# A change to a kernel

A Trainium2 kernel in Tile. Each change is traced through the code before it is run; then its result is given, and at the end why.

## The inputs

From the reference program:

~~~python
D_MODEL = 1024
BATCH = 1
SEQ = 512
DEPTH = 2
D_FF = 2816
N_SUB = 3
W_A = D_MODEL // 2
W_B = D_MODEL // 2
H_A = 8
DH_A = W_A // H_A
G_B = 8
DG_B = W_B // G_B
CONV_A = 4
CONV_B = 31
LRU_C = 8.0
W_C = D_MODEL
H_C = 8
DH_C = W_C // H_C
CHUNK = 128
EPS = 1e-6
kernel_name = "hybrid_rglru_conformer_gmlp_block"
_first_inputs = setup_inputs
_narrow_inputs = setup_inputs
~~~

The reference program's inputs, by name, type and shape:

~~~text
x: float32 [1, 512, 1024]
c: float32 [1, 1024]
ada_w: float32 [2, 1024, 9216]
ada_b: float32 [2, 9216]
norm_pre: float32 [2, 3, 1024]
norm_post: float32 [2, 3, 1024]
ffn_w13: float32 [2, 2, 1024, 5632]
ffn_w2: float32 [2, 2, 2816, 1024]
ab_w_in: float32 [1, 1024, 2048]
a_conv_w: float32 [1, 4, 512]
a_conv_b: float32 [1, 512]
a_gate_w: float32 [1, 8, 64, 128]
a_gate_b: float32 [1, 8, 128]
a_lam: float32 [1, 512]
b_conv_w: float32 [1, 31, 512]
b_conv_b: float32 [1, 512]
b_norm_g: float32 [1, 512]
b_norm_b: float32 [1, 512]
ab_w_out: float32 [1, 1024, 1024]
c_w_in: float32 [1, 1024, 2048]
c_b_in: float32 [1, 2048]
c_norm_g: float32 [1, 1024]
c_norm_b: float32 [1, 1024]
c_w_s: float32 [1, 8, 128, 128]
c_b_s: float32 [1, 8, 128]
c_w_out: float32 [1, 1024, 1024]
~~~

## The kernel

This version passes the check below. Parts that the changes do not touch are left out, as marked.

~~~python
from contextlib import ExitStack
import concourse.bass as bass
import concourse.tile as tile
from concourse import mybir
from concourse._compat import with_exitstack
F32 = mybir.dt.float32
F32R = mybir.dt.float32r
I32 = mybir.dt.int32
AF = mybir.ActivationFunctionType
ALU = mybir.AluOpType
ADD, SUB, MUL, MAX, MIN = ALU.add, ALU.subtract, ALU.mult, ALU.max, ALU.min
P = 128
D = 1024
T = 512
KT = D // P
DFF = 2816
CHUNKS = ((0, 7), (7, 14), (14, 22))
NPAIR = 22
EPS = 1e-6
NTAIL = 7
MTAIL = 6
PRE = 2
HPOOL = 4
TMP = 4
TMPH = 6
CP = 2
NPE = 8
NPOOL = 12
PUMP = 9
NPART = 3
AT1 = (0, 1, 5)
AT2 = (0, 2, 6)
HALVES = ((0, 256), (256, 512))
_VEC = [
    ("ada_b", 144), ("pre", 48), ("post", 48), ("acw", 16), ("acb", 4), ("lam", 4), ("gbr", 4), ("gbi", 4),
    ("bcw", 124), ("bcb", 4), ("bng", 4), ("bnb", 4), ("cbu", 8), ("cng", 8), ("cnb", 8),
]
_OFF = {}
# ... lines 39 to 42 left out
NVEC = _n
@with_exitstack
def trunk_kernel(ctx: ExitStack, tc: tile.TileContext, a: dict, out: bass.AP):
    nc = tc.nc
    V, S, PE, G = nc.vector, nc.scalar, nc.tensor, nc.gpsimd
    cst = ctx.enter_context(tc.tile_pool(name="cst", bufs=1))
    sb = ctx.enter_context(tc.tile_pool(name="sb", bufs=1))
    ps = ctx.enter_context(tc.tile_pool(name="ps", bufs=1, space=bass.MemoryType.PSUM))
    uid = [0]
    def nm(base):
        uid[0] += 1
        return f"{base}_{uid[0]}"
    def t_tmp(w=T):
        if w == 256:
            return sb.tile([P, w], F32, tag="tmph", bufs=TMPH, name=nm("tmph"))
        return sb.tile([P, w], F32, tag="tmp", bufs=TMP, name=nm("tmp"))
    def t_small(w):
        return sb.tile([P, w], F32, tag=f"small{w}", bufs=6, name=nm("sm"))
    def t_hid(dt=F32):
        return sb.tile([P, T], dt, tag="hid", bufs=16, name=nm("hid"))
    def t_y():
        return sb.tile([P, T], F32, tag="y", bufs=8, name=nm("y"))
    def t_raw():
        return sb.tile([P, 1024], F32, tag="raw", bufs=4, name=nm("raw"))
    def t_mm(shape=(P, T)):
        return ps.tile(list(shape), F32, tag="mm", bufs=6, name=nm("mm"))
    def t_st():
        return ps.tile([P, T], F32, tag="st", bufs=2, name=nm("st"))
    cb = cst.tile([P, D], F32, name="cb")
    nc.sync.dma_start(cb, a["c"].partition_broadcast(P))
    vec = cst.tile([P, NVEC], F32, name="vec")
    nc.sync.dma_start(vec, a["vec"])
    def vc(name, i=0, w=None):
        o, n = _OFF[name]
        return vec[:, o + i : o + i + (n - i if w is None else w)]
    ones = cst.tile([P, P], F32, name="ones")
    V.memset(ones, 1.0)
    ident = cst.tile([P, P], F32, name="ident")
    G.affine_select(
        out=ident, in_=ones, pattern=[[-1, P]], compare_op=ALU.is_equal, fill=0.0, base=0, channel_multiplier=1
    )
    th0 = t_raw()
    S.activation(th0, cb, AF.Tanh, scale=0.5)
    V.scalar_tensor_tensor(cb, th0, 1.0, cb, op0=ADD, op1=MUL)
    V.tensor_scalar(cb, cb, 0.5, None, op0=MUL)
    modc = cst.tile([P, 144], F32, name="modc")
    drv = cst.tile([P, 144], F32, name="drv")
    def dcol(ph, typ, f, w=1):
        o = ph * 24 + typ * 8 + f
        return drv[:, o : o + w]
    def ada_block(ph, typ, f):
        i = ph * 24 + typ * 8 + f
        w = t_raw()
        nc.sync.dma_start(w, a["ada_w"][i])
        V.scalar_tensor_tensor(w, w, 1.0, cb, op0=MUL, op1=MUL, accum_out=modc[:, i : i + 1])
    def ada_fin(ph, typ, f, w):
        i = ph * 24 + typ * 8 + f
        m = modc[:, i : i + w]
        d = dcol(ph, typ, f, w)
        n = ph * 8 + f
        if typ == 0:
            V.tensor_tensor(d, m, vc("ada_b", i, w), op=ADD)
            return
        V.tensor_tensor(m, m, vc("ada_b", i, w), op=ADD)
        V.scalar_tensor_tensor(d, m, 1.0, vc("pre" if typ == 1 else "post", n, w), op0=ADD, op1=MUL)
        if typ == 2 and ph % 3 != 1:
            V.tensor_scalar(d, d, 0.5, None, op0=MUL)
    def ada_jobs(ph, typs):
        jobs = []
        for typ in typs:
            for f in range(KT):
                def job(typ=typ, f=f):
                    ada_block(ph, typ, f)
                    if f == KT - 1:
                        ada_fin(ph, typ, 0, KT)
                jobs.append(job)
        return jobs
    bg = []
    def run_bg(n=1):
        for _ in range(n):
            if bg:
                bg.pop(0)()
    def load_w(src, cols, eng=V):
        raw = t_raw()
        nc.sync.dma_start(raw[:, :cols], src)
        wh = sb.tile([P, 1024], F32R, tag="wh", bufs=8, name=nm("wh"))
        wl = sb.tile([P, 1024], F32R, tag="wl", bufs=8, name=nm("wl"))
        S.activation(wh[:, :cols], raw[:, :cols], AF.Copy)
        eng.tensor_tensor(wl[:, :cols], raw[:, :cols], wh[:, :cols].bitcast(F32), op=SUB)
        return wh, wl
    def split(hi, lo, src, scale=None):
        if scale is None:
            S.activation(hi, src, AF.Copy)
            V.tensor_tensor(lo, src, hi.bitcast(F32), op=SUB)
        else:
            S.activation(hi, src, AF.Copy, scale=scale)
            V.scalar_tensor_tensor(lo, src, scale, hi.bitcast(F32), op0=MUL, op1=SUB)
    def mm3(o, w, c0, hi, lo, start, stop, shared=False):
        wh, wl = w[0][:, c0 : c0 + P], w[1][:, c0 : c0 + P]
        PE.matmul(o, lhsT=wl, rhs=hi, start=start, stop=False, skip_group_check=shared)
        PE.matmul(o, lhsT=wh, rhs=hi, start=False, stop=False, skip_group_check=shared)
        PE.matmul(o, lhsT=wh, rhs=lo, start=False, stop=stop, skip_group_check=shared)
    def rsqrt(src, scale):
        w = src.shape[1]
        v, y, q = t_small(w), t_small(w), t_small(w)
        V.tensor_scalar(v, src, scale, EPS, op0=MUL, op1=ADD)
        V.tensor_scalar(y.bitcast(I32), v.bitcast(I32), -0.5, float(0x5F3759DF), op0=MUL, op1=ADD)
        V.tensor_scalar(v, v, -0.5, None, op0=MUL)
        for _ in range(3):
            if w <= 2:
                for i in range(w):
                    c = slice(i, i + 1)
                    V.tensor_scalar(q[:, c], y[:, c], y[:, c], v[:, c], op0=MUL, op1=MUL)
                for i in range(w):
                    c = slice(i, i + 1)
                    V.tensor_scalar(y[:, c], q[:, c], 1.5, y[:, c], op0=ADD, op1=MUL)
            else:
                V.tensor_tensor(q, y, y, op=MUL)
                V.tensor_tensor(q, q, v, op=MUL)
                V.scalar_tensor_tensor(y, q, 1.5, y, op0=ADD, op1=MUL)
        return y
    def rms_stat(acc, w):
        n = w // P
        st = t_st()
        for i in range(n):
            PE.matmul(st[:, i : i + 1], lhsT=acc[:, i * P : (i + 1) * P], rhs=ones[:, 0:1], start=True, stop=True)
        return rsqrt(st[:, :n], 1.0 / D)
    def rms_bcast(y):
        n = y.shape[1]
        bc = t_st()
        for i in range(n):
            PE.matmul(
                bc[:, i * P : (i + 1) * P], lhsT=y[:, i : i + 1].to_broadcast([P, P]), rhs=ident, start=True, stop=True
            )
        return bc[:, : n * P]
    xs = [cst.tile([P, T], F32, name=f"x{f}") for f in range(KT)]
    hh = [cst.tile([P, T], F32R, name=f"hh{f}") for f in range(KT)]
    hl = [cst.tile([P, T], F32R, name=f"hl{f}") for f in range(KT)]
    for f in range(KT):
        nc.sync.dma_start(xs[f], a["x"][f])
    class SumSq:
        def __init__(self, w):
            self.w = w
            self.acc = None
        def add(self, src):
            if self.acc is None:
                self.acc = t_tmp(T) if self.w == T else sb.tile([P, 256], F32, tag="acc", bufs=3, name=nm("acc"))
                S.activation(self.acc, src, AF.Square)
                return
            t = t_tmp(self.w)
            S.activation(t, src, AF.Square)
            G.tensor_tensor(self.acc, self.acc, t, op=ADD)
    def pre_h(ph, f, bc, lo, hi):
        t = t_tmp(hi - lo)
        V.scalar_tensor_tensor(t, xs[f][:, lo:hi], dcol(ph, 1, f), bc, op0=MUL, op1=MUL)
        S.activation(hh[f][:, lo:hi], t, AF.Identity, bias=dcol(ph, 0, f))
        V.scalar_tensor_tensor(
            hl[f][:, lo:hi], t, dcol(ph, 0, f), hh[f][:, lo:hi].bitcast(F32), op0=ADD, op1=SUB
        )
    def chain(ph, ys, ssq, lo, hi, last):
        y = rms_stat(ssq.acc, hi - lo)
        yield
        bc = rms_bcast(y)
        sq = SumSq(hi - lo)
        for f in range(KT):
            t = t_tmp(hi - lo)
            V.scalar_tensor_tensor(t, ys[f][:, lo:hi], dcol(ph, 2, f), bc, op0=MUL, op1=MUL)
            V.tensor_tensor(xs[f][:, lo:hi], xs[f][:, lo:hi], t, op=ADD)
            if last:
                nc.sync.dma_start(out[f * P : (f + 1) * P, lo:hi], xs[f][:, lo:hi])
            else:
                sq.add(xs[f][:, lo:hi])
        if last:
            return
        yield
        y = rms_stat(sq.acc, hi - lo)
        yield
        bc = rms_bcast(y)
        for f in range(KT):
            pre_h(ph + 1, f, bc, lo, hi)
    def weave(steps, gen, at):
        for n, step in enumerate(steps):
            step()
            for _ in range(at.count(n)):
                next(gen, None)
        for _ in gen:
            pass
    class PairHead:
        def __init__(self, src, evac):
            self.src, self.evac_pair = src, evac
            self.w = {}
            self.banks = {}
        def units(self, ks):
            for k in ks:
                self.w[k] = load_w(self.src[k], 768, G if k < HPOOL else V)
        def alloc(self, lo, hi):
            if hi - lo == T:
                prs = [(t_mm(), t_mm()) for _ in range(3)]
                self.banks[lo] = [(g[:, :], u[:, :]) for g, u in prs]
                return False
            prs = [t_mm((P, 2, 256)) for _ in range(3)]
            self.banks[lo] = [(t[:, 0, :], t[:, 1, :]) for t in prs]
            return True
        def mm_k(self, k, lo, hi, shared):
            for p in range(3):
                for s in range(2):
                    mm3(
                        self.banks[lo][p][s], self.w[k], (2 * p + s) * P, hh[k][:, lo:hi], hl[k][:, lo:hi],
                        start=(k == 0 and not (shared and s == 1)), stop=(k == KT - 1), shared=shared,
                    )
        def mm(self, lo, hi):
            shared = self.alloc(lo, hi)
            return [lambda k=k: self.mm_k(k, lo, hi, shared) for k in range(KT)]
        def evac(self, lo, hi):
            for p in range(3):
                self.evac_pair(p, *self.banks[lo][p], lo, hi)
    class FFN:
        def __init__(self, ph, n):
            self.ph = ph
            self.r, self.w2 = a[f"w13r{n}"], [a[f"w2{c}{n}"] for c in range(3)]
            self.hid = {}
            self.head = PairHead(a[f"w13h{n}"], self.evac)
        def evac(self, j, g, u, lo, hi):
            if j not in self.hid:
                self.hid[j] = (t_hid(F32R), t_hid(F32R))
            h, l = self.hid[j]
            t = t_tmp(hi - lo)
            S.activation(t, g, AF.Tanh, scale=0.5)
            V.scalar_tensor_tensor(t, t, 1.0, g, op0=ADD, op1=MUL)
            V.scalar_tensor_tensor(t, t, 0.5, u, op0=MUL, op1=MUL)
            split(h[:, lo:hi], l[:, lo:hi], t)
        def pair(self, j):
            wg = load_w(self.r[2 * (j - 3)], 1024)
            g = t_mm()
            for k in range(KT):
                mm3(g, wg, k * P, hh[k], hl[k], k == 0, k == KT - 1)
            run_bg()
            wu = load_w(self.r[2 * (j - 3) + 1], 1024)
            u = t_mm()
            for k in range(KT):
                mm3(u, wu, k * P, hh[k], hl[k], k == 0, k == KT - 1)
            self.evac(j, g, u, 0, T)
            run_bg()
        def down(self, c, f, w, lo, hi):
            j0, j1 = CHUNKS[c]
            o = t_mm((P, hi - lo))
            for j in range(j0, j1):
                h, l = self.hid[j]
                mm3(o, w, (j - j0) * P, h[:, lo:hi], l[:, lo:hi], j == j0, j == j1 - 1)
            if c == 0:
                S.activation(self.ys[f][:, lo:hi], o, AF.Copy)
            else:
                V.tensor_tensor(self.ys[f][:, lo:hi], self.ys[f][:, lo:hi], o, op=ADD)
        def w2_unit(self, c, f):
            j0, j1 = CHUNKS[c]
            return load_w(self.w2[c][f], (j1 - j0) * P)
        def rest(self):
            self.ys = [t_y() for _ in range(KT)]
            self.ssq = [SumSq(256) for _ in range(2)]
            for c, (j0, j1) in enumerate(CHUNKS):
                for j in range(max(j0, 3), j1):
                    self.pair(j)
                for f in range(KT if c < 2 else KT - NTAIL):
                    w = self.w2_unit(c, f)
                    self.down(c, f, w, 0, T)
                    if f % 2 == 1:
                        run_bg()
                    if c == 2:
                        for i, (lo, hi) in enumerate(HALVES):
                            self.ssq[i].add(self.ys[f][:, lo:hi])
            self.wt = {f: self.w2_unit(2, f) for f in range(KT - NTAIL, KT)}
        def tail(self, i):
            lo, hi = HALVES[i]
            def step(f):
                self.down(2, f, self.wt[f], lo, hi)
                self.ssq[i].add(self.ys[f][:, lo:hi])
            return [lambda f=f: step(f) for f in range(KT - NTAIL, KT)]
    class Proj:
        def rest_proj(self):
            self.ys = [None] * KT
            self.ssq = [SumSq(256) for _ in range(2)]
            for f in range(KT - MTAIL):
                w = load_w(self.wo[f], 1024)
                self.one(f, w, 0, T)
                for i, (lo, hi) in enumerate(HALVES):
                    self.ssq[i].add(self.ys[f][:, lo:hi])
            self.wt = {f: load_w(self.wo[f], 1024) for f in range(KT - MTAIL, KT)}
        def one(self, f, w, lo, hi):
            o = t_mm((P, hi - lo))
            for k in range(KT):
                mm3(o, w, k * P, self.pr[k][0][:, lo:hi], self.pr[k][1][:, lo:hi], k == 0, k == KT - 1)
            if self.ys[f] is None:
                self.ys[f] = t_y()
            S.activation(self.ys[f][:, lo:hi], o, AF.Copy)
        def tail(self, i):
            lo, hi = HALVES[i]
            def step(f):
                self.one(f, self.wt[f], lo, hi)
                self.ssq[i].add(self.ys[f][:, lo:hi])
            return [lambda f=f: step(f) for f in range(KT - MTAIL, KT)]
    def feat(src, w, c0=0):
        o = t_mm()
        for k in range(KT):
            mm3(o, w, c0 + k * P, hh[k], hl[k], k == 0, k == KT - 1)
        return o
    class MixAB(Proj):
        def __init__(self, ph):
            self.ph = ph
            self.wo = a["ab_out"]
            self.v = {}
            self.pr = [None] * KT
            self.head = PairHead(a["ab_h"], self.evac)
        def evac(self, j, val, gate, lo, hi):
            if j not in self.v:
                self.v[j] = t_y()
            t = t_tmp(hi - lo)
            S.activation(t, gate, AF.Tanh, scale=0.5)
            V.scalar_tensor_tensor(self.v[j][:, lo:hi], t, 1.0, val, op0=ADD, op1=MUL)
        def consts(self):
            self.bw = cst.tile([P, 124], F32, name="bw")
            V.tensor_scalar(self.bw, vc("bcw"), 0.5, None, op0=MUL)
            self.hb = cst.tile([P, 4], F32, name="hb")
            V.tensor_scalar(self.hb, vc("bnb"), 0.5, None, op0=MUL)
            self.grp = cst.tile([P, 2], F32, name="grp")
            V.memset(self.grp, 0.0)
            V.memset(self.grp[0:64, 0:1], 1.0 / 64)
            V.memset(self.grp[64:128, 1:2], 1.0 / 64)
            blk = t_tmp(P)
            V.memset(blk, 0.0)
            V.memset(blk[0:64, 0:64], 1.0 / 64)
            V.memset(blk[64:128, 64:128], 1.0 / 64)
            self.cen = cst.tile([P, P], F32, name="cen")
            V.tensor_tensor(self.cen, ident, blk, op=SUB)
            self.decay()
        def decay(self):
            lam = vc("lam")
            k = lambda n: cst.tile([P, 4], F32, name=n)
            x, n, r, e, q, s = k("dx"), k("dn"), k("dr"), k("de"), k("dq"), k("ds")
            it = cst.tile([P, 4], I32, name="di")
# ... lines 382 to 412 left out
        def conv_pe(self, j):
            w = load_w(a["b_diag"][j], NPE * P)
            vs = sb.tile([P, 1024], F32R, tag="wl", bufs=8, name=nm("vs"))
            vh, vl = vs[:, :T], vs[:, T:]
            split(vh, vl, self.v[j], scale=0.5)
            o = t_mm()
            for i in range(NPE):
                c = T - 2 * i
                mm3(o[:, 2 * i :], w, i * P, vh[:, :c], vl[:, :c], i == 0, i == NPE - 1)
            self.ad[j] = o
        def conv31(self, j):
# ... lines 424 to 430 left out
            for i, s in enumerate(taps[1:]):
                if i * NPOOL // n != (i + 1) * NPOOL // n:
                    q = sb.tile([P, T], F32, tag="cp", bufs=CP, name=nm("cp"))
# ... lines 434 to 471 left out
        def conv4(self, j, o):
            x = t_y()
            w = lambda s: vc("acw", j * 4 + 3 - s, 1)
            V.tensor_scalar(x, o, w(0), vc("acb", j, 1), op0=MUL, op1=ADD)
            for s in range(1, 4):
                V.scalar_tensor_tensor(x[:, s:], o[:, : T - s], w(s), x[:, s:], op0=MUL, op1=ADD)
            return x
        def gates(self, j, x):
            gr, gi = t_mm(), t_mm()
            PE.matmul(gr, lhsT=self.gw[0][:, j * P : (j + 1) * P], rhs=x, start=True, stop=True)
            PE.matmul(gi, lhsT=self.gw[1][:, j * P : (j + 1) * P], rhs=x, start=True, stop=True)
            r, i = t_tmp(), t_tmp()
            S.activation(r, gr, AF.Sigmoid, bias=vc("gbr", j, 1))
            S.activation(i, gi, AF.Sigmoid, bias=vc("gbi", j, 1))
            V.tensor_tensor(x, i, x, op=MUL)
            return r
        def recur(self, j, x, r):
            t = t_tmp()
            S.activation(t, r, AF.Tanh, scale=self.chalf[:, j : j + 1])
            S.activation(r, r, AF.Exp, scale=self.cneg[:, j : j + 1])
            V.scalar_tensor_tensor(t, r, 1.0, t, op0=ADD, op1=MUL)
            V.tensor_scalar(r, t, -1.0, 1.0, op0=MUL, op1=ADD)
            V.scalar_tensor_tensor(t, t, 2.0, t, op0=SUB, op1=MUL)
            V.tensor_scalar(t, t, -1.0, 1e-30, op0=MUL, op1=MAX)
            S.activation(t, t, AF.Sqrt)
            V.tensor_tensor(t, t, x, op=MUL)
            V.tensor_tensor_scan(x, r, t, 0.0, op0=MUL, op1=ADD)
        def gated(self, j, x, o):
            ga = t_tmp()
            S.activation(ga, o, AF.Gelu_apprx_tanh)
            V.tensor_tensor(x, x, ga, op=MUL)
            h, l = t_hid(F32R), t_hid(F32R)
            split(h, l, x)
            self.pr[j] = (h, l)
        def rest(self):
            self.gw = [t_hid(), t_hid()]
            for i in range(2):
                nc.sync.dma_start(self.gw[i], a["gate_w"][:, i * T : (i + 1) * T])
            x = {}
            self.cv, self.ad = {}, {}
            conv, norms = [], []
            def pump(n):
                for _ in range(n):
                    while conv:
                        if next(conv[0][1], 0) is None:
                            break
                        norms.append(self.norm_b(conv.pop(0)[0]))
            def nstep(n=1):
                for _ in range(n):
                    if norms and next(norms[0], 0) == 0:
                        norms.pop(0)
            def tap(j):
                self.conv_pe(j)
                conv.append((j, self.conv31(j)))
            val = feat(None, load_w(a["ab_r"][0], 1024))
            gate = feat(None, load_w(a["ab_r"][1], 1024))
            tap(0)
            pump(PUMP)
            self.evac(3, val, gate, 0, T)
            for j in range(4):
                o = feat(None, load_w(a["ab_r"][2 + j], 1024))
                x[j] = self.conv4(j, o)
                if j < 3:
                    tap(j + 1)
                pump(PUMP)
                nstep()
                self.recur(j, x[j], self.gates(j, x[j]))
            for j in range(4):
                o = feat(None, load_w(a["ab_r"][6 + j], 1024))
                self.gated(j, x[j], o)
                pump(PUMP)
                nstep()
            self.ys = [None] * KT
            self.ssq = [SumSq(256) for _ in range(2)]
            self.wt = {f: load_w(self.wo[f], 1024) for f in range(KT)}
            part = {}
            for f in range(NPART):
                part[f] = t_mm()
                self.acc_k(part[f], f, range(4), 0, T)
                pump(PUMP)
                nstep()
            pump(1000)
            nstep(100)
            for f in range(KT - MTAIL):
                self.acc_k(part[f], f, range(4, KT), 0, T)
                self.put(f, part[f], 0, T)
                for i, (lo, hi) in enumerate(HALVES):
                    self.ssq[i].add(self.ys[f][:, lo:hi])
            self.part = part
        def acc_k(self, o, f, ks, lo, hi):
            for k in ks:
                mm3(
                    o, self.wt[f], k * P, self.pr[k][0][:, lo:hi], self.pr[k][1][:, lo:hi], k == 0,
                    k == KT - 1 and (hi == T or f >= NPART), shared=f < NPART,
                )
        def put(self, f, o, lo, hi):
            if self.ys[f] is None:
                self.ys[f] = t_y()
            S.activation(self.ys[f][:, lo:hi], o, AF.Copy)
        def tail(self, i):
            lo, hi = HALVES[i]
            def step(f):
                if f in self.part:
                    o = self.part[f][:, lo:hi]
                    self.acc_k(o, f, range(4, KT), lo, hi)
                else:
                    o = t_mm((P, hi - lo))
                    self.acc_k(o, f, range(KT), lo, hi)
                self.put(f, o, lo, hi)
                self.ssq[i].add(self.ys[f][:, lo:hi])
            return [lambda f=f: step(f) for f in range(KT - MTAIL, KT)]
    class MixC(Proj):
        def __init__(self, ph):
            self.ph = ph
            self.wo = a["c_out"]
            self.head = self
            self.w = {}
            self.banks = {}
            self.v = {}
            self.pr = [None] * KT
        def units(self, ks):
            for k in ks:
                self.w[k] = load_w(a["c_v"][k], 1024, G if k < HPOOL else V)
        def mm(self, lo, hi):
            toks = range(lo // P, hi // P)
            groups = [[(t, fh) for t in toks for fh in range(2)]]
            if lo:
                groups = [[(t, fh) for t in toks] for fh in range(2)]
            def step(grp, k):
                if k == 0:
                    for g in grp:
                        self.banks[g] = t_mm()
                wh, wl = self.w[k]
                for t, fh in grp:
                    o = self.banks[t, fh]
                    h, l = hh[k][:, t * P : (t + 1) * P], hl[k][:, t * P : (t + 1) * P]
                    c = slice(fh * T, (fh + 1) * T)
                    PE.matmul(o, lhsT=h, rhs=wl[:, c], start=(k == 0), stop=False)
                    PE.matmul(o, lhsT=h, rhs=wh[:, c], start=False, stop=False)
                    PE.matmul(o, lhsT=l, rhs=wh[:, c], start=False, stop=(k == KT - 1))
            return [lambda g=g, k=k: step(g, k) for g in groups for k in range(KT)]
        def consts(self):
            self.bias = t_raw()
            nc.sync.dma_start(self.bias, a["c_bv"].partition_broadcast(P))
        def spatial(self):
            bs = t_raw()
            nc.sync.dma_start(bs, a["c_bs"].partition_broadcast(P))
            self.ws = [t_hid(), t_hid()]
            self.e = [t_hid(), t_hid()]
            for i in range(2):
                raw = t_tmp()
                nc.sync.dma_start(raw, a["c_ws"][:, i * T : (i + 1) * T])
                G.affine_select(
                    out=self.ws[i], in_=raw, pattern=[[0, 4], [1, P]], compare_op=ALU.is_ge, fill=0.0, base=0,
                    channel_multiplier=-1,
                )
                rs = t_st()
                PE.matmul(rs, lhsT=ones, rhs=self.ws[i], start=True, stop=True)
                for h in range(4):
                    c = slice(h * P, (h + 1) * P)
                    V.scalar_tensor_tensor(
                        self.e[i][:, c], rs[:, c], vc("cnb", 4 * i + h, 1), bs[:, i * T + h * P : i * T + (h + 1) * P],
                        op0=MUL, op1=ADD,
                    )
        def evac(self, lo, hi):
            for t in range(lo // P, hi // P):
                stats = t_small(12)
                for fh in range(2):
                    self.v[t, fh] = t_hid()
                    v = self.v[t, fh]
                    V.tensor_tensor(v, self.banks[t, fh], self.bias[:, fh * T : (fh + 1) * T], op=ADD)
                    S.activation(v, v, AF.Gelu_apprx_tanh)
                    V.bn_stats(stats[:, 6 * fh : 6 * fh + 6], v)
                mv = t_small(2)
                V.bn_aggr(mv, stats)
                y = rsqrt(mv[:, 1:2], 1.0)
                for fh in range(2):
                    v = self.v[t, fh]
                    V.tensor_scalar(v, v, mv[:, 0:1], y, op0=SUB, op1=MUL)
        def mixed(self, j, u):
            o = t_mm()
            i, c = j // 4, (j % 4) * P
            for t in range(4):
                PE.matmul(
                    o[:, t * P : (t + 1) * P], lhsT=self.v[t, i][:, c : c + P], rhs=self.ws[i][:, c : c + P],
                    start=True, stop=True,
                )
            m = t_tmp()
            V.scalar_tensor_tensor(
                m.rearrange("p (i c) -> p i c", c=P), o.rearrange("p (i c) -> p i c", c=P), vc("cng", j, 1),
                self.e[i][:, c : c + P].unsqueeze(1).to_broadcast([P, 4, P]), op0=MUL, op1=ADD,
            )
            V.tensor_tensor(m, m, u, op=MUL)
            h, l = t_hid(F32R), t_hid(F32R)
            split(h, l, m)
            self.pr[j] = (h, l)
        def rest(self):
            self.spatial()
            u = {}
            for j in range(KT):
                o = feat(None, load_w(a["c_u"][j], 1024))
                u[j] = t_y()
                S.activation(u[j], o, AF.Gelu_apprx_tanh, bias=vc("cbu", j, 1))
                if j >= 1:
                    self.mixed(j - 1, u[j - 1])
            self.mixed(KT - 1, u[KT - 1])
            self.rest_proj()
    phases = [FFN(0, 0), MixAB(1), FFN(2, 1), FFN(3, 2), MixC(4), FFN(5, 3)]
    ssq = SumSq(T)
    for f in range(KT):
        ssq.add(xs[f])
    bc = rms_bcast(rms_stat(ssq.acc, T))
    bcs = t_tmp()
    S.activation(bcs, bc, AF.Copy)
    ph = phases[0]
    ph.head.alloc(0, T)
    for f in range(KT):
        ada_block(0, 1, f)
        ada_fin(0, 1, f, 1)
        ada_block(0, 0, f)
        ada_fin(0, 0, f, 1)
        ph.head.units([f])
        pre_h(0, f, bcs, 0, T)
        ph.head.mm_k(f, 0, T, False)
    ph.head.evac(0, T)
    bg.extend(ada_jobs(0, (2,)))
    for n, ph in enumerate(phases):
        last = n == len(phases) - 1
        for m in {0: (1, 2), 2: (3,), 3: (4, 5)}.get(n, ()):
            bg.extend(ada_jobs(m, (1, 0, 2)))
        if n != 1:
            with tc.manual_schedule(engines={nc.tensor.engine}):
                ph.rest()
        else:
            ph.rest()
        msc = tc.manual_schedule(engines={nc.tensor.engine})
        msc.__enter__()
        run_bg(100)
        if not last:
            nxt = phases[n + 1]
            if hasattr(nxt, "consts"):
                nxt.consts()
            nxt.head.units(range(PRE))
        for step in ph.tail(0):
            step()
        weave(ph.tail(1), chain(n, ph.ys, ph.ssq[0], 0, 256, last), AT1)
        if last:
            for _ in chain(n, ph.ys, ph.ssq[1], 256, 512, last):
                pass
            msc.__exit__(None,None,None)
            break
        nxt.head.units(range(PRE, KT))
        weave(nxt.head.mm(0, 256), chain(n, ph.ys, ph.ssq[1], 256, 512, last), AT2)
        nxt.head.evac(0, 256)
        for step in nxt.head.mm(256, 512):
            step()
        nxt.head.evac(256, 512)
        msc.__exit__(None,None,None)
def _lay_out(i):
    import numpy as np
    i = {k: np.asarray(v) for k, v in i.items()}
    col = lambda v: np.ascontiguousarray(v).reshape(-1, P).T
    o = {}
    o["x"] = i["x"][0].T.reshape(KT, P, T)
    o["c"] = i["c"]
    o["ada_w"] = i["ada_w"].transpose(0, 2, 1).reshape(144, P, D)
    gb = i["a_gate_b"][0]
    taps = lambda w: w[0].reshape(w.shape[1], 4, P).transpose(2, 1, 0).reshape(P, -1)
    o["vec"] = np.concatenate(
        [
            col(i["ada_b"]), col(i["norm_pre"]), col(i["norm_post"]), taps(i["a_conv_w"]), col(i["a_conv_b"]),
            col(i["a_lam"]), col(gb[:, :64]), col(gb[:, 64:]), taps(i["b_conv_w"]), col(i["b_conv_b"]),
            col(i["b_norm_g"]), col(i["b_norm_b"]), col(i["c_b_in"][0, :D]), col(i["c_norm_g"]), col(i["c_norm_b"]),
        ],
        axis=1,
    )
    def kmajor(w, tiles):
        k = w.reshape(w.shape[0] // P, P, w.shape[1] // P, P)
        return k[:, :, tiles].reshape(k.shape[0], P, len(tiles) * P)
    def mmajor(w, tiles):
        k = w.reshape(w.shape[0] // P, P, w.shape[1] // P, P)
        return k[:, :, tiles].transpose(2, 1, 0, 3).reshape(len(tiles), P, k.shape[0] * P)
    for n in range(4):
        w13, w2 = i["ffn_w13"][n // 2, n % 2], i["ffn_w2"][n // 2, n % 2]
        o[f"w13h{n}"] = kmajor(w13, [0, 22, 1, 23, 2, 24])
        o[f"w13r{n}"] = mmajor(w13, [t for j in range(3, NPAIR) for t in (j, j + NPAIR)])
        for c, (j0, j1) in enumerate(CHUNKS):
            o[f"w2{c}{n}"] = mmajor(w2[j0 * P : j1 * P], list(range(KT)))
    w = i["ab_w_in"][0]
    o["ab_h"] = kmajor(w, [8, 12, 9, 13, 10, 14])
    o["ab_r"] = mmajor(w, [11, 15, 4, 5, 6, 7, 0, 1, 2, 3])
    cw = i["b_conv_w"][0].reshape(31, 4, P)
    dg = np.zeros((4, P, NPE, P), np.float32)
    for n in range(NPE):
        for j in range(4):
            dg[j, np.arange(P), n, np.arange(P)] = cw[30 - 2 * n, j]
    o["b_diag"] = dg.reshape(4, P, NPE * P)
    o["ab_out"] = mmajor(i["ab_w_out"][0], list(range(KT)))
    gw = np.zeros((P, 8, P), np.float32)
    for h in range(8):
        s = slice((h % 2) * 64, (h % 2) * 64 + 64)
        gw[s, h // 2, s] = i["a_gate_w"][0, h, :, :64]
        gw[s, 4 + h // 2, s] = i["a_gate_w"][0, h, :, 64:]
    o["gate_w"] = gw.reshape(P, 1024)
    w = i["c_w_in"][0]
    o["c_v"] = kmajor(w, list(range(8, 16)))
    o["c_u"] = mmajor(w, list(range(8)))
    o["c_out"] = mmajor(i["c_w_out"][0], list(range(KT)))
    o["c_ws"] = i["c_w_s"][0].transpose(2, 0, 1).reshape(P, 1024)
    o["c_bv"] = i["c_b_in"][:, D:]
    o["c_bs"] = i["c_b_s"].reshape(1, D)
    return {k: np.ascontiguousarray(v) for k, v in o.items()}
def kernel(**inputs):
# ... lines 785 to 791 left out
    for name, v in _lay_out(inputs).items():
        arrays[f"in_{name}_dram"] = v
        args[name] = nc.dram_tensor(
            f"in_{name}_dram", v.shape, _mybir.dt.from_np(v.dtype), kind="ExternalInput"
        ).ap()
    out = nc.dram_tensor("out_0_dram", (D, T), F32, kind="ExternalOutput").ap()
# ... lines 798 to 802 left out
~~~

## The check

Each version is built for the chip and then run in the instruction-level simulator with its race detector on. The run must end, and the outputs must be finite and agree with the reference within bounds. A version can fail by a data race, a semaphore race, a deadlock, NaN or inf, wrong values, a read of memory that it has not written, or a refusal by the build. The simulator fills memory that was never written with NaN and refuses most reads of bytes that still belong to an earlier tile. Tile gives a tile its slot at its first write; tiles of one tag take their slots in the order in which the code first writes them, while other ready work may be reordered; a deadlock over slots is found when the kernel is built. The race detector takes semaphore waits and drains, with what follows from them, as order. Queue order serves between TensorE's matmuls and transposes, except in the row-tile case below; on another engine it does not order a compute instruction's write after an earlier compute instruction's read, whatever the distance. It also counts as data races, when nothing orders them, two engines on one PSUM bank and 32-partition quadrant, reads included; two matmuls from different row tiles of one tiling mode into one bank and quadrant; and two Pool instructions in which different Q7 cores both read or both write the same 16 partitions, the cores being counted from each operand's start partition. A wait on an engine's compute instruction covers its earlier compute instructions. Most reads of SBUF or PSUM bytes last written under another tensor's name are refused, padding included.

## Change 1, to the kernel above

~~~diff
--- before.py
+++ after.py
@@ -18,7 +18,7 @@
 NPAIR = 22
 EPS = 1e-6
 NTAIL = 7
-MTAIL = 6
+MTAIL = 7
 PRE = 2
 HPOOL = 4
 TMP = 4
@@ -27,9 +27,19 @@
 NPE = 8
 NPOOL = 12
 PUMP = 9
+HP = (0, 2, 4, 5, 6)
+MAN = True
+HLAG = 2
+FILLG = (2, 2)
+LATE = 3
+FILL = (1, 1, 1, 1)
+W_0, W_ST, W_BC, W_UP, W_SQ, W_H = 1.8, 3.0, 0.6, 0.9, 1.4, 0.8
+SQ_V = (8,)
 NPART = 3
 AT1 = (0, 1, 5)
 AT2 = (0, 2, 6)
+RS_K, RS_M, RS_LAM = 1595932672.0, 0.7968772241196176, 1.7184540125001495
+RS_B = (-0.909977446949489, 0.8672014441568064, -0.9214060018510342, 1.468497630945705)
 HALVES = ((0, 256), (256, 512))
 _VEC = [
     ("ada_b", 144), ("pre", 48), ("post", 48), ("acw", 16), ("acb", 4), ("lam", 4), ("gbr", 4), ("gbi", 4),
@@ -90,9 +100,9 @@
     def dcol(ph, typ, f, w=1):
         o = ph * 24 + typ * 8 + f
         return drv[:, o : o + w]
-    def ada_block(ph, typ, f):
+    def ada_block(ph, typ, f, w=None):
         i = ph * 24 + typ * 8 + f
-        w = t_raw()
+        w = t_raw() if w is None else w
         nc.sync.dma_start(w, a["ada_w"][i])
         V.scalar_tensor_tensor(w, w, 1.0, cb, op0=MUL, op1=MUL, accum_out=modc[:, i : i + 1])
     def ada_fin(ph, typ, f, w):
@@ -122,13 +132,57 @@
         for _ in range(n):
             if bg:
                 bg.pop(0)()
+    class Flow:
+        def __init__(self):
+            self.t, self.gens, self.fills, self.pool, self.busy = 0.0, [], [], [], False
+        def tick(self, dt):
+            self.t += dt
+            if self.busy:
+                return
+            self.busy = True
+            for g in list(self.gens):
+                while g in self.gens and g[0] <= self.t:
+                    w = next(g[1], None)
+                    if w is None:
+                        self.gens.remove(g)
+                    else:
+                        g[0] = max(g[0], self.t - 0.5) + w
+            self.busy = False
+        def start(self, gen, delay=0.0):
+            self.gens.append([self.t + delay, gen])
+        def flush(self):
+            self.busy = True
+            while self.gens:
+                for _ in self.gens[0][1]:
+                    pass
+                self.gens.pop(0)
+            self.busy = False
+        def until(self, g, cond):
+            self.busy = True
+            while not cond():
+                next(g)
+            self.busy = False
+        def fill(self, n=1, m=0):
+            for q, c in ((self.fills, n), (self.pool, m)):
+                for _ in range(c):
+                    if q:
+                        q.pop(0)[1]()
+    flow = Flow()
     def load_w(src, cols, eng=V):
+        return split_w(fetch_w(src, cols), cols, eng)
+    def fetch_w(src, cols):
         raw = t_raw()
         nc.sync.dma_start(raw[:, :cols], src)
+        return raw
+    def split_w(raw, cols, eng):
         wh = sb.tile([P, 1024], F32R, tag="wh", bufs=8, name=nm("wh"))
         wl = sb.tile([P, 1024], F32R, tag="wl", bufs=8, name=nm("wl"))
         S.activation(wh[:, :cols], raw[:, :cols], AF.Copy)
-        eng.tensor_tensor(wl[:, :cols], raw[:, :cols], wh[:, :cols].bitcast(F32), op=SUB)
+        low = lambda e: e.tensor_tensor(wl[:, :cols], raw[:, :cols], wh[:, :cols].bitcast(F32), op=SUB)
+        if eng in (1, 2):
+            (flow.fills if eng == 1 else flow.pool).append((wh, lambda: low(V if eng == 1 else G)))
+        else:
+            low(eng)
         return wh, wl
     def split(hi, lo, src, scale=None):
         if scale is None:
@@ -142,30 +196,34 @@
         PE.matmul(o, lhsT=wl, rhs=hi, start=start, stop=False, skip_group_check=shared)
         PE.matmul(o, lhsT=wh, rhs=hi, start=False, stop=False, skip_group_check=shared)
         PE.matmul(o, lhsT=wh, rhs=lo, start=False, stop=stop, skip_group_check=shared)
+        flow.tick(3 * o.shape[1] / 2400)
     def rsqrt(src, scale):
         w = src.shape[1]
-        v, y, q = t_small(w), t_small(w), t_small(w)
-        V.tensor_scalar(v, src, scale, EPS, op0=MUL, op1=ADD)
-        V.tensor_scalar(y.bitcast(I32), v.bitcast(I32), -0.5, float(0x5F3759DF), op0=MUL, op1=ADD)
-        V.tensor_scalar(v, v, -0.5, None, op0=MUL)
-        for _ in range(3):
-            if w <= 2:
-                for i in range(w):
-                    c = slice(i, i + 1)
-                    V.tensor_scalar(q[:, c], y[:, c], y[:, c], v[:, c], op0=MUL, op1=MUL)
-                for i in range(w):
-                    c = slice(i, i + 1)
-                    V.tensor_scalar(y[:, c], q[:, c], 1.5, y[:, c], op0=ADD, op1=MUL)
-            else:
-                V.tensor_tensor(q, y, y, op=MUL)
-                V.tensor_tensor(q, q, v, op=MUL)
-                V.scalar_tensor_tensor(y, q, 1.5, y, op0=ADD, op1=MUL)
+        v, y, q, t = t_small(w), t_small(w), t_small(w), t_small(w)
+        V.tensor_scalar(v, src, scale * RS_LAM, EPS * RS_LAM, op0=MUL, op1=ADD)
+        V.tensor_scalar(y.bitcast(I32), v.bitcast(I32), -0.5, RS_K, op0=MUL, op1=ADD)
+        V.tensor_tensor(q, y, y, op=MUL)
+        if w <= 2:
+            for i in range(w):
+                c = slice(i, i + 1)
+                V.tensor_scalar(q[:, c], q[:, c], v[:, c], -RS_M, op0=MUL, op1=ADD)
+        else:
+            V.tensor_tensor(q, q, v, op=MUL)
+            V.tensor_scalar(q, q, -RS_M, None, op0=ADD)
+        V.scalar_tensor_tensor(t, q, RS_B[0], q, op0=ADD, op1=MUL)
+        V.scalar_tensor_tensor(t, t, RS_B[1], q, op0=ADD, op1=MUL)
+        V.scalar_tensor_tensor(t, t, RS_B[2], q, op0=ADD, op1=MUL)
+        V.scalar_tensor_tensor(y, t, RS_B[3], y, op0=ADD, op1=MUL)
         return y
-    def rms_stat(acc, w):
-        n = w // P
+    def rms_stat(ssq):
+        n = ssq.w // P
         st = t_st()
         for i in range(n):
-            PE.matmul(st[:, i : i + 1], lhsT=acc[:, i * P : (i + 1) * P], rhs=ones[:, 0:1], start=True, stop=True)
+            for m, part in enumerate(ssq.parts):
+                PE.matmul(
+                    st[:, i : i + 1], lhsT=part[:, i * P : (i + 1) * P], rhs=ones[:, 0:1], start=(m == 0),
+                    stop=(m == len(ssq.parts) - 1),
+                )
         return rsqrt(st[:, :n], 1.0 / D)
     def rms_bcast(y):
         n = y.shape[1]
@@ -181,70 +239,96 @@
     for f in range(KT):
         nc.sync.dma_start(xs[f], a["x"][f])
     class SumSq:
-        def __init__(self, w):
-            self.w = w
-            self.acc = None
-        def add(self, src):
-            if self.acc is None:
-                self.acc = t_tmp(T) if self.w == T else sb.tile([P, 256], F32, tag="acc", bufs=3, name=nm("acc"))
-                S.activation(self.acc, src, AF.Square)
-                return
-            t = t_tmp(self.w)
+        def __init__(self, w, dve=SQ_V):
+            self.w, self.dve = w, dve
+            self.n = 0
+            self.parts = []
+        def add(self, src, late=None):
+            self.n += 1
+            if self.n == 1:
+                t = t_tmp(T) if self.w == T else sb.tile([P, 256], F32, tag="acc", bufs=3, name=nm("acc"))
+            else:
+                t = t_tmp(self.w)
             S.activation(t, src, AF.Square)
-            G.tensor_tensor(self.acc, self.acc, t, op=ADD)
-    def pre_h(ph, f, bc, lo, hi):
-        t = t_tmp(hi - lo)
+            if self.n == 1:
+                self.parts.append(t)
+            elif late is not None:
+                late.append(lambda: V.tensor_tensor(self.parts[0], self.parts[0], t, op=ADD))
+            else:
+                (V if self.n in self.dve else G).tensor_tensor(self.parts[0], self.parts[0], t, op=ADD)
+    def pre_h(ph, f, bc, lo, hi, t):
         V.scalar_tensor_tensor(t, xs[f][:, lo:hi], dcol(ph, 1, f), bc, op0=MUL, op1=MUL)
         S.activation(hh[f][:, lo:hi], t, AF.Identity, bias=dcol(ph, 0, f))
-        V.scalar_tensor_tensor(
+        return lambda: V.scalar_tensor_tensor(
             hl[f][:, lo:hi], t, dcol(ph, 0, f), hh[f][:, lo:hi].bitcast(F32), op0=ADD, op1=SUB
         )
+    have = {}
     def chain(ph, ys, ssq, lo, hi, last):
-        y = rms_stat(ssq.acc, hi - lo)
-        yield
+        y = rms_stat(ssq)
+        flow.fill(0, FILLG[0])
+        yield W_ST
         bc = rms_bcast(y)
+        flow.fill(FILL[0])
+        yield W_BC
         sq = SumSq(hi - lo)
+        late = []
+        def scaled(f):
+            y = ys[f][:, lo:hi]
+            V.scalar_tensor_tensor(y, y, dcol(ph, 2, f), bc, op0=MUL, op1=MUL)
+        scaled(0)
         for f in range(KT):
-            t = t_tmp(hi - lo)
-            V.scalar_tensor_tensor(t, ys[f][:, lo:hi], dcol(ph, 2, f), bc, op0=MUL, op1=MUL)
-            V.tensor_tensor(xs[f][:, lo:hi], xs[f][:, lo:hi], t, op=ADD)
+            if f < KT - 1:
+                scaled(f + 1)
+            V.tensor_tensor(xs[f][:, lo:hi], xs[f][:, lo:hi], ys[f][:, lo:hi], op=ADD)
             if last:
                 nc.sync.dma_start(out[f * P : (f + 1) * P, lo:hi], xs[f][:, lo:hi])
             else:
-                sq.add(xs[f][:, lo:hi])
+                sq.add(xs[f][:, lo:hi], late if f >= KT - LATE else None)
+            yield W_UP
         if last:
             return
-        yield
-        y = rms_stat(sq.acc, hi - lo)
-        yield
+        for n, add in enumerate(late):
+            if n == len(late) - 1:
+                flow.fill(FILL[1])
+            add()
+        flow.fill(0, FILLG[1])
+        yield W_SQ
+        y = rms_stat(sq)
+        flow.fill(FILL[2])
+        yield W_ST
         bc = rms_bcast(y)
+        flow.fill(FILL[3])
+        yield W_BC
+        low = []
         for f in range(KT):
-            pre_h(ph + 1, f, bc, lo, hi)
-    def weave(steps, gen, at):
-        for n, step in enumerate(steps):
-            step()
-            for _ in range(at.count(n)):
-                next(gen, None)
-        for _ in gen:
-            pass
+            low.append(pre_h(ph + 1, f, bc, lo, hi, ys[f][:, lo:hi]))
+            if f >= HLAG:
+                low.pop(0)()
+                have[lo] += 1
+            yield W_H
+        for go in low:
+            go()
+            have[lo] += 1
+            yield W_H / 2
     class PairHead:
-        def __init__(self, src, evac):
-            self.src, self.evac_pair = src, evac
-            self.w = {}
+        def __init__(self, src, evac, n=3):
+            self.src, self.evac_pair, self.n = src, evac, n
+            self.w, self.raw = {}, {}
             self.banks = {}
-        def units(self, ks):
-            for k in ks:
-                self.w[k] = load_w(self.src[k], 768, G if k < HPOOL else V)
+        def fetch(self, k):
+            self.raw[k] = fetch_w(self.src[k], 2 * self.n * P)
+        def split(self, k, eng):
+            self.w[k] = split_w(self.raw.pop(k), 2 * self.n * P, eng)
         def alloc(self, lo, hi):
             if hi - lo == T:
-                prs = [(t_mm(), t_mm()) for _ in range(3)]
+                prs = [(t_mm(), t_mm()) for _ in range(3)] + [(t_st(), t_st())]
                 self.banks[lo] = [(g[:, :], u[:, :]) for g, u in prs]
                 return False
             prs = [t_mm((P, 2, 256)) for _ in range(3)]
             self.banks[lo] = [(t[:, 0, :], t[:, 1, :]) for t in prs]
             return True
         def mm_k(self, k, lo, hi, shared):
-            for p in range(3):
+            for p in range(self.n):
                 for s in range(2):
                     mm3(
                         self.banks[lo][p][s], self.w[k], (2 * p + s) * P, hh[k][:, lo:hi], hl[k][:, lo:hi],
@@ -254,14 +338,15 @@
             shared = self.alloc(lo, hi)
             return [lambda k=k: self.mm_k(k, lo, hi, shared) for k in range(KT)]
         def evac(self, lo, hi):
-            for p in range(3):
+            for p in range(self.n):
                 self.evac_pair(p, *self.banks[lo][p], lo, hi)
     class FFN:
         def __init__(self, ph, n):
             self.ph = ph
             self.r, self.w2 = a[f"w13r{n}"], [a[f"w2{c}{n}"] for c in range(3)]
             self.hid = {}
-            self.head = PairHead(a[f"w13h{n}"], self.evac)
+            self.j0 = 4 if ph == 0 else 3
+            self.head = PairHead(a[f"w13h{n}"], self.evac, self.j0)
         def evac(self, j, g, u, lo, hi):
             if j not in self.hid:
                 self.hid[j] = (t_hid(F32R), t_hid(F32R))
@@ -272,12 +357,12 @@
             V.scalar_tensor_tensor(t, t, 0.5, u, op0=MUL, op1=MUL)
             split(h[:, lo:hi], l[:, lo:hi], t)
         def pair(self, j):
-            wg = load_w(self.r[2 * (j - 3)], 1024)
+            wg = load_w(self.r[2 * (j - self.j0)], 1024)
             g = t_mm()
             for k in range(KT):
                 mm3(g, wg, k * P, hh[k], hl[k], k == 0, k == KT - 1)
             run_bg()
-            wu = load_w(self.r[2 * (j - 3) + 1], 1024)
+            wu = load_w(self.r[2 * (j - self.j0) + 1], 1024)
             u = t_mm()
             for k in range(KT):
                 mm3(u, wu, k * P, hh[k], hl[k], k == 0, k == KT - 1)
@@ -300,7 +385,7 @@
             self.ys = [t_y() for _ in range(KT)]
             self.ssq = [SumSq(256) for _ in range(2)]
             for c, (j0, j1) in enumerate(CHUNKS):
-                for j in range(max(j0, 3), j1):
+                for j in range(max(j0, self.j0), j1):
                     self.pair(j)
                 for f in range(KT if c < 2 else KT - NTAIL):
                     w = self.w2_unit(c, f)
@@ -585,13 +670,14 @@
             self.ph = ph
             self.wo = a["c_out"]
             self.head = self
-            self.w = {}
+            self.w, self.raw = {}, {}
             self.banks = {}
             self.v = {}
             self.pr = [None] * KT
-        def units(self, ks):
-            for k in ks:
-                self.w[k] = load_w(a["c_v"][k], 1024, G if k < HPOOL else V)
+        def fetch(self, k):
+            self.raw[k] = fetch_w(a["c_v"][k], 1024)
+        def split(self, k, eng):
+            self.w[k] = split_w(self.raw.pop(k), 1024, eng)
         def mm(self, lo, hi):
             toks = range(lo // P, hi // P)
             groups = [[(t, fh) for t in toks for fh in range(2)]]
@@ -609,6 +695,7 @@
                     PE.matmul(o, lhsT=h, rhs=wl[:, c], start=(k == 0), stop=False)
                     PE.matmul(o, lhsT=h, rhs=wh[:, c], start=False, stop=False)
                     PE.matmul(o, lhsT=l, rhs=wh[:, c], start=False, stop=(k == KT - 1))
+                    flow.tick(3 * T / 2400)
             return [lambda g=g, k=k: step(g, k) for g in groups for k in range(KT)]
         def consts(self):
             self.bias = t_raw()
@@ -677,24 +764,33 @@
             self.mixed(KT - 1, u[KT - 1])
             self.rest_proj()
     phases = [FFN(0, 0), MixAB(1), FFN(2, 1), FFN(3, 2), MixC(4), FFN(5, 3)]
-    ssq = SumSq(T)
+    ph = phases[0]
+    tag = lambda t: sb.tile([P, 1024], F32, tag=t, bufs=8, name=nm("ad"))
+    ssq = SumSq(T, range(KT + 1))
     for f in range(KT):
         ssq.add(xs[f])
-    bc = rms_bcast(rms_stat(ssq.acc, T))
-    bcs = t_tmp()
-    S.activation(bcs, bc, AF.Copy)
-    ph = phases[0]
+    with tc.high_priority():
+        y = rms_stat(ssq)
+        bc = rms_bcast(y)
+        bcs = t_tmp()
+        S.activation(bcs, bc, AF.Copy)
     ph.head.alloc(0, T)
     for f in range(KT):
-        ada_block(0, 1, f)
+        ada_block(0, 1, f, tag("wh"))
         ada_fin(0, 1, f, 1)
-        ada_block(0, 0, f)
+        ada_block(0, 0, f, tag("wl"))
         ada_fin(0, 0, f, 1)
-        ph.head.units([f])
-        pre_h(0, f, bcs, 0, T)
+        ph.head.fetch(f)
+        ph.head.split(f, G if f < HPOOL else V)
+        pre_h(0, f, bcs, 0, T, t_tmp())()
         ph.head.mm_k(f, 0, T, False)
     ph.head.evac(0, T)
     bg.extend(ada_jobs(0, (2,)))
+    def done(head, k):
+        while any(x is head.w[k][0] for x, _ in flow.fills):
+            flow.fill()
+        while any(x is head.w[k][0] for x, _ in flow.pool):
+            flow.fill(0, 1)
     for n, ph in enumerate(phases):
         last = n == len(phases) - 1
         for m in {0: (1, 2), 2: (3,), 3: (4, 5)}.get(n, ()):
@@ -704,29 +800,58 @@
                 ph.rest()
         else:
             ph.rest()
-        msc = tc.manual_schedule(engines={nc.tensor.engine})
-        msc.__enter__()
         run_bg(100)
-        if not last:
-            nxt = phases[n + 1]
-            if hasattr(nxt, "consts"):
-                nxt.consts()
-            nxt.head.units(range(PRE))
-        for step in ph.tail(0):
-            step()
-        weave(ph.tail(1), chain(n, ph.ys, ph.ssq[0], 0, 256, last), AT1)
-        if last:
-            for _ in chain(n, ph.ys, ph.ssq[1], 256, 512, last):
-                pass
-            msc.__exit__(None,None,None)
-            break
-        nxt.head.units(range(PRE, KT))
-        weave(nxt.head.mm(0, 256), chain(n, ph.ys, ph.ssq[1], 256, 512, last), AT2)
-        nxt.head.evac(0, 256)
-        for step in nxt.head.mm(256, 512):
-            step()
-        nxt.head.evac(256, 512)
-        msc.__exit__(None,None,None)
+        nxt = None if last else phases[n + 1]
+        if hasattr(nxt, "consts"):
+            nxt.consts()
+        with tc.manual_schedule(engines={nc.tensor.engine, nc.vector.engine} if MAN else {nc.tensor.engine}):
+            fetched = 0
+            def split_next(k):
+                nonlocal fetched
+                if last:
+                    return
+                while fetched < min(KT, k + 4):
+                    nxt.head.fetch(fetched)
+                    fetched += 1
+                if k >= 0:
+                    nxt.head.split(k, 2 if k in HP else 1)
+            split_next(-1)
+            free = 8 - len(ph.wt)
+            units = list(range(KT))
+            for k in range(free):
+                split_next(units.pop(0))
+            for step in ph.tail(0):
+                step()
+            have.update({0: 0, 256: 0})
+            first = chain(n, ph.ys, ph.ssq[0], 0, 256, last)
+            flow.start(first, W_0)
+            for step in ph.tail(1):
+                step()
+                if units:
+                    split_next(units.pop(0))
+            while units:
+                split_next(units.pop(0))
+            def second_half():
+                yield from chain(n, ph.ys, ph.ssq[1], 256, 512, last)
+                if not last:
+                    nxt.head.evac(0, 256)
+            second = second_half()
+            flow.start(second, W_0)
+            if last:
+                flow.flush()
+                break
+            for k, step in enumerate(nxt.head.mm(0, 256)):
+                if k < KT:
+                    done(nxt.head, k)
+                    flow.until(first, lambda: have[0] > k)
+                step()
+            flow.until(second, lambda: have[256] > 0)
+            for k, step in enumerate(nxt.head.mm(256, 512)):
+                if k < KT:
+                    flow.until(second, lambda: have[256] > k)
+                step()
+            flow.flush()
+            nxt.head.evac(256, 512)
 def _lay_out(i):
     import numpy as np
     i = {k: np.asarray(v) for k, v in i.items()}
@@ -753,8 +878,9 @@
         return k[:, :, tiles].transpose(2, 1, 0, 3).reshape(len(tiles), P, k.shape[0] * P)
     for n in range(4):
         w13, w2 = i["ffn_w13"][n // 2, n % 2], i["ffn_w2"][n // 2, n % 2]
-        o[f"w13h{n}"] = kmajor(w13, [0, 22, 1, 23, 2, 24])
-        o[f"w13r{n}"] = mmajor(w13, [t for j in range(3, NPAIR) for t in (j, j + NPAIR)])
+        h = 4 if n == 0 else 3
+        o[f"w13h{n}"] = kmajor(w13, [t for j in range(h) for t in (j, j + NPAIR)])
+        o[f"w13r{n}"] = mmajor(w13, [t for j in range(h, NPAIR) for t in (j, j + NPAIR)])
         for c, (j0, j1) in enumerate(CHUNKS):
             o[f"w2{c}{n}"] = mmajor(w2[j0 * P : j1 * P], list(range(KT)))
     w = i["ab_w_in"][0]
~~~

### Trace

1. The diff, in order.
- Constants: `MTAIL` 6→7, plus flow weights, `SQ_V`, `RS_*`.
- `ada_block` takes an outside tile (tags `wh`/`wl`).
- `Flow`: a build-time clock placing generator steps and deferred `low` writes. `load_w` becomes `fetch_w` + `split_w`; tags `raw` (4), `wh` (8), `wl` (8).
- `mm3` ticks the clock.
- `rsqrt`: seed plus quartic, four `small` tiles instead of three.
- `rms_stat` takes `ssq.parts`. `SumSq` can put adds on V or defer them (`acc` 3, `tmph` 6).
- `pre_h` and `chain`: `ys` serves as scratch, low parts are delayed, `have` counts.
- `PairHead`: `n` pairs, a fourth pair in the `st` banks; FFN 0 has `j0` = 4; the layout changes to match.
- `MixC`: fetch/split and a tick.
- Prologue: `high_priority`, all sums on V.
- Main loop: TensorE and VectorE in manual order.

2. `MTAIL` = 7 in `MixAB`. `NPART` = 3 opens `part[0..2]`; `rest` closes f=0 only. Does part 1 end badly when finished by halves? `tail(0)` step 1 runs `acc_k` with k 4..7 on columns 0:256, with `start` false and `stop` false since `hi` ≠ T; `tail(1)` does 256:512 with `stop` true. `start` was issued once at k=0 over 512 columns, and the Trainium skill says later matmuls add where the bits are set. `shared` is true for f<3. Two of six `mm` banks stay held and four rotate. Closed.

3. `wh` slots. In FFN and MixC `wt` has 7 entries, so `free` = 1 and unit 0 takes the slot of the finished f=0 weight. After `tail(1)` step n, unit n takes the slot of `wt[n]`, read last in that step. In MixAB `wt` has 8, `free` = 0; `wt[0]` was finished in `rest`, so unit 0 fits after step 1, unit 1 after step 2, and unit 7 after the loop. No slot waits on later TensorE work.

4. Can deferred `low` writes deadlock over `raw`? `fetch(k+4)` may wait for a raw tile whose `low` comes later in code. The danger is a `wl` written earlier in code that needs a raw released only by a `wl` written later.
FFN by hand: each half-width `mm3` ticks 0.32, so a step is 2.56. The chain runs at 1.92 (`fill(0, 2)`: pool holds unit 0, low 0), 4.8 (low 1), and eight updates from 5.4 up to about 11.7. At 12.8, units 0..4 are split: `fill(1)` gives low 3, then the pool gives 2 and 4. Order 0,1,3,2,4, then 5,6,7.
With four raw slots, raw 3 needs no release, raw 4 one (low 0), raw 7 four (0,1,3,2). All precede in code.

5. Entering MixC, `self.bias = t_raw()` keeps one slot until the last `evac`, leaving three. Raw 3 needs one release (low 0), raw 4 two (0,1), raw 5 three, raw 6 four, raw 7 five (0,1,3,2,4). The written order meets each. low 3 on V precedes low 2, but needs only low 0.

6. MixAB has different steps: 1.28 twice, then 2.56. At 1.92 unit 0 is already split (low 0), at 4.8 unit 1 (low 1), at 12.8 units 0..4: lows 3,2,4. Unit 7 is split after the loop. The next V fill may emit low 7 before 5 and 6; raw 7 needs four releases, 0,1,3,2, already emitted. No cycle.

7. Could a matmul read an unwritten `wl`? `done(nxt.head, k)` pops fills or pool until unit k is emitted, before `step()` k. MixC has 16 steps in its second half, all after all eight `done` calls. Closed.

8. Could it read unfinished `hh`/`hl`? `flow.until(first, lambda: have[0] > k)` precedes step k, and `have` rises only after the `hl` write is emitted. The generator bumps it eight times, so k=7 is met before exhaustion and `next` raises nothing. `busy` prevents re-entry; the chain's own matmuls do not tick. The second half does the same with `have[256]`.

9. `ys` as scratch. `scaled` overwrites `ys[f][:, lo:hi]` after `rms_stat` took the squares; the square's read and the in-place write are ordered as tile accesses. `pre_h` reuses the slice after the `xs` add. MixAB's `evac` wants `t_y` while 8 `ys` hold the 8 slots; `second_half` emits it after the whole second chain, so slots are free by earlier code. The last phase returns before `pre_h`.

10. PSUM. `st` has two banks. Overlap at most holds `first`'s second broadcast and one tile of `second`: a statistics tile is freed by the first `rsqrt` line, and `second`'s broadcast by its `scaled(7)` before its next statistics. In the prologue the fourth pair takes `st` after the `bcs` copy. MixC's second half uses 4+2 banks, then two more, which need `evac(0, 256)`. That may be emitted after the group starts, but it needs only first-half matmuls and V work that does not depend on the new group. No cycle.

11. `tmph`: `late` holds tiles of f=5,6,7 until the adds, three of six; others are freed by adds emitted at once. `acc` has three slots, more than enough: two `ssq` are live at once, and each `sq` follows the last read of its own half's `ssq`. `small2`: four per call, with at most two live `y` from before, six in all. Fits.

12. `rsqrt` values. With r = y²v and q = r−M, the factor wanted is sqrt(λ/r). At q=0: sqrt(1.71845/0.79688) = 1.46850, which is `RS_B[3]`. First derivative −0.5·1.4685/0.79688 = −0.9214, `RS_B[2]`; then 0.8672 and about −0.907 against 0.8672 and −0.910, leading term about 0.996 against 1. v carries λ in scale and EPS. For |q| near 0.1 the fifth-order remainder is about 1e-5 before fitting. Every line writes its output before it is read; `tensor_scalar` with a pointer and an immediate is an ordinary form, and the only PSUM input is alone.

13. Layout. `w13h0` has 8 tiles, 1024 columns, equal to `2 * self.n * P`; `w13r0` starts at j=4 and `pair` indexes `2 * (j - self.j0)`, last 35 of 36. Others keep 768 and 3. `tag("wh")` is 1024 four-byte values, the existing slot size, so SBUF does not grow.

14. Manual V order: each V instruction needs earlier code or Pool and ScalarE work that is free to run; the raw waits of steps 4 to 6 are the only backward ones. Pool operands keep all 128 partitions from partition 0. `split` methods do not hide the outer `split`, as class scope is not searched. conv31, norm_b, decay and kernel are partly left out and not edited.

15. No fault was met. The riskiest access is the deferred `wl` write against four (or three) raw slots; the order 0,1,3,2,4 from `fill`, and `done` before each step, close it. A deadlock at build is the residual risk. Forecast: it passes.

Verdict before the run: it passes the check (chance of passing: 82 in 100).

### Result

The version passed the check.

## Why change 1 passed

A near version deadlocked:

~~~text
DeadlockException: Deadlock detected!
Tile y_536_3400 (needed by I-3403, InstTensorScalarPtr from kernel.py::445) is waiting for a slot of tag 'y' of pool 'sb' (bufs=8); all of that tag's slots are held by y_534_3396, y_86_545, y_87_546, y_88_547, y_89_548, y_90_549, y_91_550, y_92_551.
Tile wh_553_3619 (needed by I-3621, InstActivation from kernel.py::180) is waiting for a slot of tag 'wh' of pool 'sb' (bufs=8); all of that tag's slots are held by wh_467_2872, wh_473_2910, wh_481_2959, wh_489_3007, wh_495_3052, wh_504_3100, wh_509_3137, wh_549_3588.
[cut]
~~~

From that version to this one:

~~~diff
--- before.py
+++ after.py
@@ -832,5 +832,9 @@
             while units:
                 split_next(units.pop(0))
-            second = chain(n, ph.ys, ph.ssq[1], 256, 512, last)
+            def second_half():
+                yield from chain(n, ph.ys, ph.ssq[1], 256, 512, last)
+                if not last:
+                    nxt.head.evac(0, 256)
+            second = second_half()
             flow.start(second, W_0)
             if last:
@@ -843,5 +847,4 @@
                 step()
             flow.until(second, lambda: have[256] > 0)
-            nxt.head.evac(0, 256)
             for k, step in enumerate(nxt.head.mm(256, 512)):
                 if k < KT:
~~~

The place most easily broken is the `y` tag, 8 slots, where FFN 0 hands over to MixAB. The eight `ys` fill it. The new `pre_h` uses `ys[f][:, lo:hi]` as scratch until its deferred `hl` write, while `MixAB.evac` takes three new tiles by `t_y()`. VectorE follows code order here (`MAN = True`).

The near version called `nxt.head.evac(0, 256)` right after `flow.until(second, lambda: have[256] > 0)`. With `HLAG = 2` the generator had then emitted the first writes of f=0, 1, 2 and only the low part of f=0, so only `ys[0]` could be released. The message fits: `y_534_3396` has one slot, `y_86_545` to `y_92_551`, seven tiles, hold the rest, and `y_536_3400` waits. Its writer on VectorE stands ahead of the low part that would release `ys[1]`. That these are `ys[1]` to `ys[7]` and `v[0]`, `v[1]` is likely; the numbering agrees, since `t_tmp` takes 535. The `wh_553_3619` wait is likely a consequence.

In this version `yield from chain(...)` ends before `nxt.head.evac(0, 256)`, so all eight low parts precede it on VectorE. The deciding rule, slots freed only by last accesses in a fixed engine order, comes from the code and the message.

On a chip. No chip run of this version is shown, and a pass in the simulator leaves that open.

The trace in hindsight. The forecast was right. Step 9 decided it: `second_half` emits MixAB's `evac` after the whole second chain, so the `y` slots are freed by earlier code; the near run confirms that this placement matters. Recounted: 0.32 per half-width `mm3`, the low order 0, 1, 3, 2, 4, the 36 entries of `w13r0`, and the `RS_B` coefficients all agree with the code. Step 15 ranked the `raw` slots as riskiest, although the near version broke on `y`. The pass settles the open doubt about a build deadlock over `raw` and about the MixC banks of step 10. Step 14 left conv31, norm_b, decay and kernel aside as partly left out and unedited.

To carry over. When a change reuses old tiles as scratch in a deferred loop and fixes an engine's order, check that every last use of them on that engine precedes the first write of new tiles of the same tag. Count how many are released at the point where the new tiles are first written.
